# A change to a kernel

A Trainium2 kernel in Tile. Each change is traced through the code before it is run; then its result is given, and at the end why.

## The inputs

From the reference program:

~~~python
D_MODEL = 1024
BATCH = 1
SEQ = 512
DEPTH = 1
CHUNK = 64
Q_BLOCK = 128
N_MEM = 256
HEAD_DIM = 64
A_HEADS = 4
A_QK_DIM = HEAD_DIM
A_V_DIM = 2 * HEAD_DIM
B_HEADS = 8
B_DIM = HEAD_DIM
B_LEFT_CHUNKS = 8
B_BAND = B_LEFT_CHUNKS + 1
REL_CLIP = 128
C_HEADS = 4
C_DIM = 128
D_FF = 2816
ROPE_THETA = 10000.0
EPS = 1e-6
NEG = -1e30
N_BRANCH = 3
A_Q = A_HEADS * 2 * A_QK_DIM
A_V = A_HEADS * A_V_DIM
B_W = B_HEADS * B_DIM
C_W = C_HEADS * C_DIM
BRANCH_W = 512
IN_COLS = 2 * A_Q + A_V + 3 * B_W + C_W
kernel_name = "hybrid_streaming_diff_chunk_mem_layer"
_first_inputs = setup_inputs
_narrow_inputs = setup_inputs
~~~

The reference program's inputs, by name, type and shape:

~~~text
x: float32 [1, 512, 1024]
mem: float32 [1, 256, 1024]
ffn1_norm: float32 [1, 1024]
ffn1_wg: float32 [1, 1024, 2816]
ffn1_wu: float32 [1, 1024, 2816]
ffn1_wd: float32 [1, 2816, 1024]
mix_norm: float32 [1, 1024]
w_in: float32 [1, 1024, 3584]
a_q_norm: float32 [1, 64]
a_k_norm: float32 [1, 64]
a_lambda: float32 [1, 4, 64]
a_sub_norm: float32 [1, 128]
b_q_norm: float32 [1, 64]
b_k_norm: float32 [1, 64]
b_rel_bias: float32 [1, 8, 257]
mem_norm: float32 [1, 1024]
w_mem_kv: float32 [1, 1024, 1024]
c_q_norm: float32 [1, 128]
c_k_norm: float32 [1, 128]
w_gate: float32 [1, 1024, 3072]
b_gate: float32 [1, 3072]
w_branch: float32 [1, 3, 512, 1024]
w_out: float32 [1, 1024, 1024]
ffn2_norm: float32 [1, 1024]
ffn2_wg: float32 [1, 1024, 2816]
ffn2_wu: float32 [1, 1024, 2816]
ffn2_wd: float32 [1, 2816, 1024]
final_norm: float32 [1, 1024]
~~~

## The kernel

This version passes the check below.

~~~python
import math
from contextlib import ExitStack
import numpy as np
import concourse.bass as bass
import concourse.tile as tile
from concourse import mybir
from concourse.masks import make_identity
from concourse._compat import with_exitstack
F32 = mybir.dt.float32
F32R = mybir.dt.float32r
AF = mybir.ActivationFunctionType
ALU = mybir.AluOpType
AX = mybir.AxisListType
PSUM = bass.MemoryType.PSUM
P = 128
D = 1024
S = 512
NT = S // P
ND = D // P
DFF = 2816
NF = DFF // P
NM = 256
NMT = NM // P
EPS = 1e-6
NEG = -1e30
AHEAD = 600
PLAN_C0 = "p2 c.qt p2 c.sc p2 f4 c.sc2 p3 f2 c.qt f2 c.pt f4 c.pv"
PLAN_C = "c.sc f1 p2 u.ot c.ot p2 u.pt c.sc2 p2 u.qt p3 c.qt f1 u.sc f1 c.pt f1 u.pv f1 c.pv"
PLAN_A = "c.sc p2 c.ot c.sc2 p3 u.pt p2 u.qt u.ot p2 c.pt f2 u.sc f1 u.pv c.pv f3"
PLAN_B = "p5 u.pt p2 u.qt u.ot p2 f1 u.sc f1 u.pv f4"
PLAN_END = "p2 u.ot p1 u.pt p1 u.qt f1 u.sc f1 u.pv"
WARM = 32
CHUNKS = (4, 6, 6, 6)
HS = S // 2
LAMBDA_INIT = 0.8 - 0.6 * math.exp(-0.3 * 0)
C_SCALE = 128 ** -0.5
@with_exitstack
def layer_kernel(ctx: ExitStack, tc: tile.TileContext, a: dict, out: bass.AP):
    nc = tc.nc
    base = ctx.enter_context(tc.tile_pool(name="base", bufs=1))
    pp = ctx.enter_context(tc.tile_pool(name="pp", bufs=1, space=PSUM, reuse_waits="tile"))
    BANKS = {"s": 2, "g": 2, "p": 1, "o": 1, "t": 2}
    def f32(ap):
        return ap.bitcast(F32)
    def bank(tag):
        return pp.tile([P, 512], F32, tag=tag, name="ps_" + tag, bufs=BANKS[tag])
    turn = [0]
    def pair():
        tags = (("s", "s"), ("g", "g"), ("p", "o"))[turn[0] % 3]
        turn[0] += 1
        return [bank(t) for t in tags]
    def buf4k(name):
        return base.tile([P, 1024], F32, tag="raw", name=name, bufs=6)
    def split(raw, hi, lo, engine=None):
        nc.scalar.copy(out=hi, in_=raw)
        (engine or nc.vector).tensor_tensor(out=lo, in0=raw, in1=f32(hi), op=ALU.subtract)
    norm_pool = [None]
    def scratch(name):
        if isinstance(norm_pool[0], list):
            parts = norm_pool[0]
            parts.append(parts.pop(0))
            return parts[-1]
        pool, tag, bufs = norm_pool[0]
        return pool.tile([P, 1024], F32, tag=tag, name=name, bufs=bufs)
    def load(src, n):
        raw = buf4k("wraw")[:, :n]
        dst = raw
        if len(src.shape) == 3:
            dst = raw.rearrange("p (a b) -> p a b", a=src.shape[1])
        nc.sync.dma_start(out=dst, in_=src)
        return raw
    def weight(src, n, pool=None, tags=("whi", "wlo"), bufs=4, raw=None, engine=None):
        if raw is None:
            raw = load(src, n)
        hi, lo = ((pool or base).tile([P, 1024], F32R, tag=t, name=t, bufs=bufs)[:, :n] for t in tags)
        split(raw, hi, lo, engine)
        return hi, lo
    def mm3(ps, st, mv, first, last):
        nc.tensor.matmul(ps, lhsT=st[0], rhs=mv[0], start=first, stop=False)
        nc.tensor.matmul(ps, lhsT=st[0], rhs=mv[1], start=False, stop=False)
        return nc.tensor.matmul(ps, lhsT=st[1], rhs=mv[0], start=False, stop=last)
    def tiny(name, n=8, bufs=4):
        return base.tile([P, 8], F32, tag="y_" + name, name=name, bufs=bufs)[:, :n]
    def rsqrt(ms, who=""):
        n = ms.shape[-1]
        rs = tiny("rs" + who, n)
        nc.gpsimd.tensor_tensor(out=rs, in0=ms, in1=mhalf[:, :n], op=ALU.pow)
        return rs
    def rsqrt_mean(ss, n, inv, who):
        ms = tiny("ms" + who, n)
        nc.vector.tensor_scalar(out=ms, in0=ss, scalar1=inv, scalar2=EPS, op0=ALU.mult, op1=ALU.add)
        return rsqrt(ms, who)
    def load_gain(name):
        g = scratch("gain")
        nc.sync.dma_start(out=g, in_=a[name].partition_broadcast(P))
        return g[:, :512], g[:, 512:]
    def square_half(src, dump, ss):
        nc.scalar.activation(out=dump, in_=src, func=AF.Square, scale=1.0 / 32.0, accum_out=ss)
    def norm_half(xn, src, rs, gain, dh):
        d = slice(dh * 512, dh * 512 + 512)
        nc.vector.scalar_tensor_tensor(out=xn[:, d], in0=src[:, d], scalar=rs, in1=gain[dh],
                                       op0=ALU.mult, op1=ALU.mult)
    def transpose_half(xn, hh, hl, t, dh):
        ps = bank("t")
        for k in range(4):
            c = (dh * 4 + k) * P
            nc.tensor.transpose(ps[:, k * P:(k + 1) * P], xn[:, c:c + P], ident)
        cols = slice(t * P, (t + 1) * P)
        split(ps.rearrange("p (k t) -> p k t", k=4), hh[:, dh * 4:dh * 4 + 4, cols], hl[:, dh * 4:dh * 4 + 4, cols])
    def norm_T(src, ss, gain, h, t):
        ms = tiny("ms", 1)
        nc.vector.tensor_scalar(out=ms, in0=ss[:, 0:1], scalar1=EPS, scalar2=ss[:, 1:2], op0=ALU.add, op1=ALU.add)
        rs = rsqrt(ms)
        xn = scratch("xn")
        for dh in range(2):
            norm_half(xn, src, rs, gain, dh)
            transpose_half(xn, h[0], h[1], t, dh)
    def right_pool(name):
        return tc.tile_pool(name=name, bufs=1, side="right", reuse_waits="tile")
    def new_M(pool):
        mh, ml = (pool.tile([P, 7, 4, HS], F32R, name=n) for n in ("mhi", "mlo"))
        return {i: (mh[:, i - 1], ml[:, i - 1]) for i in range(1, 8)}
    quarters = [0]
    def quarter():
        quarters[0] += 1
        return base.tile([P, 1024], F32, tag=("w4", "kx")[quarters[0] % 2], name="quarter", bufs=2)
    def k4(ap):
        return ap.rearrange("p (k t) -> p k t", k=4)
    class Operands:
        def __init__(self, M, raw):
            self.M, self.raw = M, raw
        def rows(self, src, ss, gain, t):
            ms = tiny("ms", 1)
            nc.vector.tensor_scalar(out=ms, in0=ss[:, 0:1], scalar1=EPS, scalar2=ss[:, 1:2], op0=ALU.add, op1=ALU.add)
            rs = rsqrt(ms)
            xn = scratch("xn")
            for dh in range(2):
                norm_half(xn, src, rs, gain, dh)
                ps = bank("t")
                for k in range(4):
                    c = (dh * 4 + k) * P
                    nc.tensor.transpose(ps[:, k * P:(k + 1) * P], xn[:, c:c + P], ident)
                nc.scalar.copy(out=self.raw[dh][:, :, t * P:(t + 1) * P], in_=k4(ps))
            self.combine(t)
        def combine(self, t):
            M, (r0, r1) = self.M, self.raw
            sub = nc.vector.tensor_tensor
            cols, first = slice(t * P, (t + 1) * P), slice(t % 2 * P, (t % 2 + 1) * P)
            def part(i, raw, c):
                split(raw, M[i][0][:, :, c], M[i][1][:, :, c])
            if t < 2:
                part(1, r0[:, :, cols], cols)
                part(2, r1[:, :, cols], cols)
                return
            if t == 2:
                self.t1, self.t2 = k4(quarter()), k4(quarter())
            t1, t2 = self.t1, self.t2
            sub(out=t1[:, :, first], in0=r0[:, :, cols], in1=r0[:, :, first], op=ALU.subtract)
            sub(out=t2[:, :, first], in0=r1[:, :, cols], in1=t1[:, :, first], op=ALU.subtract)
            part(6, t2[:, :, first], first)
            if t == 3:
                lo, hi = slice(0, HS), slice(HS, S)
                split(t1, *M[5])
                t3, t4 = k4(quarter()), k4(quarter())
                sub(out=t3, in0=r1[:, :, hi], in1=r0[:, :, hi], op=ALU.subtract)
                split(t3, *M[7])
                sub(out=t4, in0=r1[:, :, lo], in1=t2, op=ALU.subtract)
                split(t4, *M[4])
                split(r1[:, :, hi], *M[3])
    def squares(src):
        ss = tiny("ss", 2)
        dump = scratch("sq")
        for dh in range(2):
            d = slice(dh * 512, dh * 512 + 512)
            square_half(src[:, d], dump[:, d], ss[:, dh:dh + 1])
        return ss
    Mp = right_pool("M1")
    M1 = new_M(Mp.__enter__())
    memp = tc.tile_pool(name="memp", bufs=1, reuse_waits="tile")
    norm_pool[0] = (memp.__enter__(), "norm", 3)
    x_dram = nc.dram_tensor("x_mid", (S, D), F32, kind="Internal").ap()
    x_sb = base.tile([P, NT, D], F32, tag="xy", name="x_sb")
    x_v = a["x"].rearrange("(t p) d -> p t d", p=P)
    w1_raw = []
    for t in range(NT):
        nc.sync.dma_start(out=x_sb[:, t, :], in_=x_v[:, t, :])
        if t == 0:
            gain1 = load_gain("ffn1_norm")
        elif t < 3:
            w1_raw.append(load(a["ffn1_w1"][0, t - 1], 1024))
    ident = base.tile([P, P], F32, name="ident")
    make_identity(nc, ident)
    identr = base.tile([P, P], F32R, name="identr")
    nc.vector.tensor_copy(out=identr, in_=ident)
    mhalf = base.tile([P, 8], F32, name="mhalf")
    nc.vector.memset(mhalf, -0.5)
    warm = bank("s")
    for _ in range(WARM):
        nc.tensor.transpose(warm[:, 0:P], ident, ident)
    def add_rows(x_sb, acc, t, dh, scale, after=None, after_half=None, sss={}):
        d = slice(dh * 512, dh * 512 + 512)
        nc.vector.scalar_tensor_tensor(out=x_sb[:, t, d], in0=acc, scalar=scale, in1=x_sb[:, t, d],
                                       op0=ALU.mult, op1=ALU.add)
        if after:
            if dh == 0:
                sss[t] = tiny("sst", 2)
            square_half(x_sb[:, t, d], acc, sss[t][:, dh:dh + 1])
            if dh == 1:
                after(t, sss[t])
            elif after_half:
                after_half(t)
    def add_product(x_sb, stat, nk, w, scale, after, rest_tags):
        chunks = [(k, 2) for k in range(0, nk, 2)]
        ntail = 3
        for dh in range(2):
            d = slice(dh * 512, dh * 512 + 512)
            acc = pair() + pair()
            def chunk(c, *where):
                k0, n = c
                src = w[k0 * P:(k0 + n) * P, d].rearrange("(k p) d -> p k d", p=P)
                return weight(src, n * 512, *where)
            def mms(t, c, wc):
                k0, n = c
                for k in range(n):
                    mm3(acc[t], stat(k0 + k, t), (wc[0][:, k * 512:k * 512 + 512], wc[1][:, k * 512:k * 512 + 512]),
                        k0 + k == 0, k0 + k == nk - 1)
            for c in chunks[:-ntail]:
                wc = chunk(c)
                for t in range(NT):
                    mms(t, c, wc)
            where = [(base, rest_tags, 2)] * 2 + [()]
            rest = [(c, chunk(c, *wh)) for c, wh in zip(chunks[-ntail:], where)]
            for t in range(NT):
                for c, wc in rest:
                    mms(t, c, wc)
                add_rows(x_sb, acc[t], t, dh, scale, after)
    class Job:
        def __init__(self, prep, run, blocks=1):
            self.prep, self.run, self.blocks = prep, run, blocks
    def run_jobs(jobs, ring):
        made = alive = 0
        for n, job in enumerate(jobs):
            while made < len(jobs) and (made <= n or alive + jobs[made].blocks <= ring):
                alive += jobs[made].blocks
                jobs[made].got = jobs[made].prep() if jobs[made].prep else None
                made += 1
            with tc.manual_schedule(engines={mybir.EngineType.PE}):
                job.run(job.got)
            alive -= job.blocks
    def ffn(pre, x_sb, M, fp, after, raws=None, before_last=None, after_half=None):
        w1 = a[pre + "_w1"]
        wd = a[pre + "_wd"]
        RING = 6
        spot = [0]
        def block(raw):
            spot[0] += 1
            if spot[0] % RING < 4:
                return weight(None, 1024, raw=raw)
            return weight(None, 1024, fp, ("fhi", "flo"), RING - 4, raw=raw)
        def mm7(ps, blk, m, first):
            for j in range(2):
                c = slice(j * HS, (j + 1) * HS)
                for k in range(4):
                    o = slice((j * 4 + k) * P, (j * 4 + k + 1) * P)
                    st, mv = tuple(w[:, o] for w in blk), tuple(v[:, k, :] for v in M[m])
                    for n, (x, y) in enumerate(((st[0], mv[0]), (st[0], mv[1]), (st[1], mv[0]))):
                        nc.tensor.matmul(ps[:, c], lhsT=x, rhs=y, start=first and j + k + n == 0,
                                         stop=k == 3 and n == 2, skip_group_check=True)
        class Item:
            def __init__(self, ft, G, g0, raws):
                self.ft, self.G, self.g0 = ft, G, g0
                self.raws = list(raws or [])
                self.pr = [None, None]
            def raw(self, i):
                while len(self.raws) <= i:
                    n = len(self.raws)
                    self.raws.append(load(w1[self.ft + n // 2, n % 2], 1024))
                return self.raws[i]
            def prep(self, p):
                add = nc.vector.tensor_tensor
                if p == 1:
                    return block(self.raw(0))
                if p == 2:
                    return block(self.raw(1))
                if p == 6:
                    self.s1, self.s2 = quarter(), quarter()
                    add(out=self.s1, in0=self.raw(2), in1=self.raw(3), op=ALU.add)
                    add(out=self.s2, in0=self.s1, in1=self.raw(0), op=ALU.subtract)
                    return block(self.s2)
                if p == 5:
                    got = block(self.s1)
                    self.s4 = quarter()
                    add(out=self.s4, in0=self.raw(1), in1=self.s2, op=ALU.subtract)
                    return got
                if p == 7:
                    s3 = quarter()
                    add(out=s3, in0=self.raw(0), in1=self.raw(2), op=ALU.subtract)
                    return block(s3)
                if p == 4:
                    return block(self.raw(3))
                return block(self.s4)
            def snap(self):
                v = fp.tile([P, 512], F32, tag="snap", name="snap", bufs=3)
                nc.scalar.copy(out=v, in_=self.y)
                return v
            def plus(self, ps, v):
                c = fp.tile([P, 512], F32, tag="cc", name="cc", bufs=3)
                nc.vector.tensor_tensor(out=c, in0=ps, in1=v, op=ALU.add)
                return c
            def gated(self, c, f, th):
                if self.pr[f] is None:
                    self.pr[f] = fp.tile([P, S], F32, tag="pr", name="pr", bufs=3)
                    self.n = 0
                sg = fp.tile([P, HS], F32, tag="sg", name="sg", bufs=2)
                nc.scalar.activation(out=sg, in_=c[:, :HS], func=AF.Silu)
                pr, cols = self.pr[f], slice(th * HS, (th + 1) * HS)
                nc.vector.tensor_tensor(out=pr[:, cols], in0=sg, in1=c[:, HS:], op=ALU.mult)
            def done(self, f):
                split(self.pr[f], *(v[:, self.g0 + f, :] for v in self.G))
            def run(self, p, blk):
                if p == 1:
                    self.y = bank("s")
                    mm7(self.y, blk, 1, True)
                    self.p1 = self.snap()
                elif p == 2:
                    x = bank("g")
                    mm7(x, blk, 2, True)
                    self.gated(self.plus(x, self.p1), 0, 0)
                elif p == 6:
                    mm7(self.y, blk, 6, False)
                    self.u2 = self.snap()
                elif p == 5:
                    self.z = bank("p" if self.ft // 2 % 2 else "o")
                    mm7(self.z, blk, 5, True)
                elif p == 7:
                    mm7(self.y, blk, 7, False)
                    self.u3 = self.snap()
                    self.gated(self.plus(self.z, self.u3), 1, 1)
                elif p == 4:
                    mm7(self.y, blk, 4, False)
                    self.gated(self.y, 1, 0)
                    self.done(1)
                else:
                    mm7(self.z, blk, 3, False)
                    self.gated(self.plus(self.z, self.u2), 0, 1)
                    self.done(0)
        def product(item, p):
            return Job(lambda: item.prep(p), lambda blk: item.run(p, blk))
        ft = 0
        for n, nf in enumerate(CHUNKS):
            last = n == len(CHUNKS) - 1
            G = [fp.tile([P, 6, S], F32R, tag=t, name=t) for t in ("gh", "gl")]
            items = [Item(ft + i, G, i, raws if ft + i == 0 else None) for i in range(0, nf, 2)]
            w = wd[ft * P:(ft + nf) * P, :]
            order = []
            if ft == 0:
                order += [(items[0], 1), (items[0], 2), (items[1], 1), (items[1], 2)]
            else:
                order += [(items[0], 1), (items[0], 2)]
            for i, item in enumerate(items):
                order += [(item, 6), (item, 5), (item, 7)]
                if i + 1 < len(items) and not (ft == 0 and i == 0):
                    order += [(items[i + 1], 1)]
                if ft == 0 and i == 0:
                    order += [(item, 4), (item, 3)]
                elif i + 1 < len(items):
                    order += [(item, 4), (item, 3), (items[i + 1], 2)]
            jobs = [product(*o) for o in order]
            end = [product(items[-1], 4), product(items[-1], 3)]
            z, other = ("p", "o") if (ft + nf) // 2 % 2 == 0 else ("o", "p")
            for dh in range(2):
                d = slice(dh * 512, dh * 512 + 512)
                acc = []
                def chunk(k, d=d):
                    return weight_block(w[k * P:(k + 2) * P, d].rearrange("(k p) d -> p k d", p=P))
                def weight_block(src):
                    return block(load(src, 1024))
                def mms(t, k0, wc, acc, G=G, nf=nf):
                    for k in range(k0, k0 + 2):
                        o = slice((k - k0) * 512, (k - k0) * 512 + 512)
                        mm3(acc[t], tuple(g[:, k, t * P:(t + 1) * P] for g in G), (wc[0][:, o], wc[1][:, o]),
                            k == 0, k == nf - 1)
                def banks(acc, dh=dh, z=z, other=other):
                    acc.extend(bank(t) for t in (("g", "g", "s", other) if dh == 0 else ("s", z, "g", "g")))
                if dh == 0 or not last:
                    def run(wc, k, acc=acc, mms=mms, banks=banks, nf=nf, dh=dh, last=last):
                        if k == 0:
                            banks(acc)
                        for t in range(NT):
                            mms(t, k, wc, acc)
                            if k == nf - 2:
                                add_rows(x_sb, acc[t], t, dh, 0.5, after if last else None, after_half)
                    for k in range(0, nf, 2):
                        jobs.append(Job(lambda k=k, chunk=chunk: chunk(k), lambda wc, k=k, run=run: run(wc, k)))
                        if dh == 0 and k == 0:
                            jobs += end
                else:
                    run_jobs(jobs, RING)
                    jobs = []
                    if before_last:
                        before_last()
                    banks(acc)
                    ws = [chunk(k) for k in range(0, nf, 2)]
                    for t in range(NT):
                        for i, wc in enumerate(ws):
                            mms(t, 2 * i, wc, acc)
                        add_rows(x_sb, acc[t], t, dh, 0.5, after)
            run_jobs(jobs, RING)
            ft += nf
    def new_G_as_raw(fp):
        return [fp.tile([P, 6, S], F32R, tag=t, name=t).bitcast(F32)[:, 0:4, :] for t in ("gh", "gl")]
    fpool = tc.tile_pool(name="ffn1", bufs=1, reuse_waits="tile")
    fp = fpool.__enter__()
    ops = Operands(M1, new_G_as_raw(fp))
    for t in range(NT):
        ops.rows(x_sb[:, t, :], squares(x_sb[:, t, :]), gain1, t)
    mix_in = {}
    def mem_rows():
        Mp.__exit__(None, None, None)
        mix_in["h2p"] = right_pool("h2p")
        p = mix_in["h2p"].__enter__()
        mix_in["h"] = tuple(p.tile([P, ND, S], F32R, name=n) for n in ("hh", "hl"))
        mix_in["mTp"] = right_pool("mTp")
        p = mix_in["mTp"].__enter__()
        mix_in["mT"] = [p.tile([P, ND, NM], F32R, name=n) for n in ("mh", "ml")]
        gain = load_gain("mem_norm")
        for t in range(NMT):
            mt = scratch("mt")
            nc.sync.dma_start(out=mt, in_=a["mem"][t * P:(t + 1) * P, :])
            norm_T(mt, squares(mt), gain, mix_in["mT"], t)
    def row_mix(t, ss):
        if t == 0:
            mix_in["g"] = load_gain("mix_norm")
        norm_T(x_sb[:, t, :], ss, mix_in["g"], mix_in["h"], t)
        nc.sync.dma_start(out=x_dram[t * P:(t + 1) * P, :], in_=x_sb[:, t, :])
    ffn("ffn1", x_sb, M1, fp, row_mix, raws=w1_raw, before_last=mem_rows)
    h2, mT = mix_in["h"], mix_in["mT"]
    fpool.__exit__(None, None, None)
    memp.__exit__(None, None, None)
    memp = tc.tile_pool(name="memw", bufs=1, reuse_waits="tile")
    mem_pool = memp.__enter__()
    def heads(ap, n):
        return ap.rearrange("p (h d) -> p h d", h=n)
    def rows_product(acc, actT, w, c0, **where):
        for c in range(4):
            wc = weight(w[c * 256:(c + 1) * 256, c0:c0 + 512].rearrange("(k p) n -> p k n", p=P), 1024, **where)
            for t, ps in enumerate(acc):
                for j in range(2):
                    k, o = 2 * c + j, slice(j * 512, j * 512 + 512)
                    mm3(ps, tuple(m[:, k, t * P:(t + 1) * P] for m in actT), (wc[0][:, o], wc[1][:, o]),
                        k == 0, k == ND - 1)
        return acc
    def head_norm(src, dst, sq):
        nh, hd = src.shape[1], src.shape[2]
        nc.scalar.activation(out=sq, in_=src, func=AF.Square)
        ss = tiny("hss", nh)
        nc.vector.tensor_reduce(out=ss, in_=sq, axis=AX.X, op=ALU.add)
        rs = rsqrt_mean(ss, nh, 1.0 / hd, "h")
        nc.vector.tensor_tensor(out=dst, in0=src, in1=rs.unsqueeze(2).broadcast_to([P, nh, hd]), op=ALU.mult)
    def norm4(ps, yn, sq, gain):
        head_norm(heads(ps, 4), heads(yn, 4), heads(sq, 4))
        v = heads(yn, 4)
        nc.vector.tensor_tensor(out=v, in0=v, in1=gain.unsqueeze(1).broadcast_to([P, 4, 128]), op=ALU.mult)
        return yn
    def heads_T(yn, dst, cols):
        ps = bank("t")
        for h in range(4):
            nc.tensor.transpose(ps[:, h * P:(h + 1) * P], yn[:, h * P:(h + 1) * P], ident)
        split(heads(ps, 4), dst[0][:, :, cols], dst[1][:, :, cols])
    mem_w = dict(pool=mem_pool, tags=("mwh", "mwl"), bufs=2)
    gck, gcq = (mem_pool.tile([P, P], F32, name="gc" + n) for n in "kq")
    for g, n in ((gck, "k"), (gcq, "q")):
        nc.sync.dma_start(out=g, in_=a[f"c_{n}_norm"].partition_broadcast(P))
    mkT = [base.tile([P, 4, NM], F32R, tag="w4", name=n, bufs=2) for n in ("mkh", "mkl")]
    mk_ps = rows_product([bank("s") for _ in range(NMT)], mT, a["w_mem_kv"], 0, **mem_w)
    for t in range(NMT):
        yn = mem_pool.tile([P, 512], F32, tag="mk", name="mk", bufs=3)
        sq = mem_pool.tile([P, 512], F32, tag="mk", name="mksq", bufs=3)
        heads_T(norm4(mk_ps[t], yn, sq, gck), mkT, slice(t * P, (t + 1) * P))
    cq_ps = rows_product([bank(t) for t in ("p", "g", "g", "o")], h2, a["w_in"], 3072)
    y_sb = base.tile([P, ND, S], F32, tag="xy", name="y_sb")
    c_rows = y_sb[:, ND - NT:, :]
    for t in range(NT):
        sq = mem_pool.tile([P, 512], F32, tag="mk", name="cqsq", bufs=3)
        norm4(cq_ps[t], c_rows[:, t, :], sq, gcq)
    lam = mem_pool.tile([P, 512], F32, tag="mk", name="lam", bufs=3)
    la = lam[:, 0:256].rearrange("p (u v d) -> p u v d", u=2, v=2)
    nc.sync.dma_start(out=la, in_=a["a_lambda"].rearrange("(u v) d -> u v d", u=2).partition_broadcast(P))
    lp = heads(lam[:, 256:384], 2)
    nc.vector.tensor_tensor(out=lp, in0=la[:, :, 0, :], in1=la[:, :, 1, :], op=ALU.mult)
    le = base.tile([P, 4], F32, name="le")
    nc.vector.tensor_reduce(out=le[:, 0:2], in_=lp, axis=AX.X, op=ALU.add)
    nc.scalar.activation(out=le[:, 0:2], in_=le[:, 0:2], func=AF.Exp)
    nlam = le[:, 2:3]
    nc.vector.tensor_scalar(out=nlam, in0=le[:, 1:2], scalar1=-LAMBDA_INIT, scalar2=le[:, 0:1],
                            op0=ALU.add, op1=ALU.subtract)
    mv_ps = rows_product([bank("s") for _ in range(NMT)], mT, a["w_mem_kv"], 512, **mem_w)
    mv = base.tile([P, NMT, 512], F32, tag="kx", name="mv", bufs=2)
    for t in range(NMT):
        nc.scalar.copy(out=mv[:, t, :], in_=mv_ps[t])
    memp.__exit__(None, None, None)
    mix_in["mTp"].__exit__(None, None, None)
    norm_pool[0] = (base, "raw", 6)
    mix_o = tc.tile_pool(name="mixo", bufs=1, reuse_waits="tile")
    mo = mix_o.__enter__()
    mix = tc.tile_pool(name="mix", bufs=1, reuse_waits="tile")
    mp = mix.__enter__()
    def bcast(name, src, n):
        g = mp.tile([P, n], F32, name=name)
        nc.sync.dma_start(out=g, in_=src.partition_broadcast(P))
        return g
    gsub = bcast("gsub", a["a_sub_norm"], 128)
    nc.vector.tensor_scalar(out=gsub, in0=gsub, scalar1=1.0 - LAMBDA_INIT, scalar2=None, op0=ALU.mult)
    gb = mp.tile([P, 2, 64], F32, name="gb")
    ga = mp.tile([P, 2, 64], F32, name="ga")
    for g, pre in ((ga, "a"), (gb, "b")):
        nc.sync.dma_start(out=g[:, 0, :], in_=a[pre + "_q_norm"].partition_broadcast(P))
        nc.sync.dma_start(out=g[:, 1, :], in_=a[pre + "_k_norm"].partition_broadcast(P))
        nc.vector.tensor_scalar(out=g[:, 0, :], in0=g[:, 0, :], scalar1=0.125, scalar2=None, op0=ALU.mult)
    cg = mp.tile([P, NT, 2, 64], F32, name="cg")
    sg = mp.tile([P, NT, 2, 64], F32, name="sg")
    rope = a["rope"].rearrange("(t p) c j -> p t c j", p=P)
    for c in range(2):
        nc.sync.dma_start(out=cg[:, :, c, :], in_=rope[:, :, 0, :])
        nc.sync.dma_start(out=sg[:, :, c, :], in_=rope[:, :, 1, :])
        nc.gpsimd.tensor_tensor(out=cg[:, :, c, :], in0=cg[:, :, c, :],
                                in1=ga[:, c, :].unsqueeze(1).broadcast_to([P, NT, 64]), op=ALU.mult)
        for hf in range(2):
            o, i = slice(hf * 32, hf * 32 + 32), slice(32 - hf * 32, 64 - hf * 32)
            nc.gpsimd.tensor_tensor(out=sg[:, :, c, o], in0=sg[:, :, c, o],
                                    in1=ga[:, c, i].unsqueeze(1).broadcast_to([P, NT, 32]), op=ALU.mult)
    hb = mp.tile([P, 24], F32, name="hb")
    with nc.allow_non_contiguous_dma(reason="3072 words, once"):
        nc.sync.dma_start(out=hb, in_=a["b_gate"].rearrange("(n p) -> p n", p=P))
    nc.vector.tensor_scalar(out=hb, in0=hb, scalar1=0.5, scalar2=None, op0=ALU.mult)
    def p_tile(name):
        return mp.tile([P, 512], F32, tag="p", name=name, bufs=4)
    def pT_tile(name):
        return mp.tile([P, 512], F32, tag="pT", name=name, bufs=2)
    def proj_rows(ps, chunks, t, n):
        cols = slice(t * P, (t + 1) * P)
        for k in range(ND):
            w = chunks[k // 2]
            o = slice((k % 2) * n, (k % 2) * n + n)
            mm3(ps[:, :n], (h2[0][:, k, cols], h2[1][:, k, cols]), (w[0][:, o], w[1][:, o]), k == 0, k == ND - 1)
            yield
    def new_oT(name):
        return (mo.tile([P, 4, S], F32R, tag="oh", name=name + "h", bufs=2),
                mo.tile([P, 4, S], F32R, tag="ol", name=name + "l", bufs=2))
    def p_transposed(pt, n):
        ps = bank("t")
        for j in range(n):
            nc.tensor.transpose(ps[:, j * P:(j + 1) * P], pt[:, j * P:(j + 1) * P], ident)
        pT = pT_tile("pT")
        nc.scalar.copy(out=pT[:, :n * P], in_=ps[:, :n * P])
        return pT
    class MemStep:
        def __init__(self, i):
            self.i = i
            self.qs = slice(i * P, (i + 1) * P)
        def qt(self):
            self.cq = [mp.tile([P, 4, P], F32R, tag="gt", name=n, bufs=2) for n in ("cqh", "cql")]
            heads_T(c_rows[:, self.i, :], self.cq, slice(0, P))
        def sc(self):
            self.sum = tiny("csum", 4)
            self.pts = []
            self.scores(0)
        def sc2(self):
            self.scores(1)
        def scores(self, hp):
            s_ps = bank("g")
            sv = heads(s_ps, 2)
            for j in range(2):
                h = 2 * hp + j
                mm3(sv[:, j, :], tuple(v[:, h, :] for v in self.cq), (mkT[0][:, h, :], mkT[1][:, h, :]), True, True)
            nm = tiny("nm", 2)
            nc.vector.tensor_reduce(out=nm, in_=sv, axis=AX.X, op=ALU.max, negate=True)
            nc.vector.tensor_scalar(out=nm, in0=nm, scalar1=C_SCALE, scalar2=None, op0=ALU.mult)
            pt = p_tile("p")
            for j in range(2):
                h = 2 * hp + j
                nc.scalar.activation(out=heads(pt, 2)[:, j, :], in_=sv[:, j, :], func=AF.Exp, scale=C_SCALE,
                                     bias=nm[:, j:j + 1], accum_out=self.sum[:, h:h + 1])
            self.pts.append(pt)
        def pt(self):
            self.pT = [p_transposed(pt, 4) for pt in self.pts]
        def pv(self):
            self.o = bank("s")
            for hp, pT in enumerate(self.pT):
                for j in range(4):
                    h, m = 2 * hp + j // NMT, j % NMT
                    hs = slice(h * P, (h + 1) * P)
                    nc.tensor.matmul(self.o[:, hs], lhsT=pT[:, j * P:(j + 1) * P], rhs=mv[:, m, hs],
                                     start=m == 0, stop=m == NMT - 1)
            nc.vector.reciprocal(out=self.sum, in_=self.sum)
            self.ot_sb = c_rows[:, self.i, :]
            nc.vector.tensor_tensor(out=heads(self.ot_sb, 4), in0=heads(self.o, 4),
                                    in1=self.sum.unsqueeze(2).broadcast_to([P, 4, P]), op=ALU.mult)
        def ot(self):
            ps = bank("t")
            for h in range(4):
                nc.tensor.transpose(ps[:, h * P:(h + 1) * P], self.ot_sb[:, h * P:(h + 1) * P], ident)
            split(heads(ps, 4), oc[0][:, :, self.qs], oc[1][:, :, self.qs])
    class Unit:
        def __init__(self, u):
            self.u, self.isa = u, u < 4
            self.ws = None
        def start(self):
            self.ws = [weight(a["w_u"][self.u, c], 768) for c in range(4)]
            self.qk = mo.tile([P, 4, S], F32R, tag="qk", name="qk", bufs=2)
            self.kx = base.tile([P, 2, S], F32R, tag="kx", name="kx", bufs=2)
            self.v = mp.tile([P, NT, P], F32, tag="vt", name="vt", bufs=2)
            if not self.isa:
                self.wb = base.tile([P, 2, 512], F32, tag="w4", name="wb", bufs=2)
                for c in range(2):
                    nc.sync.dma_start(out=self.wb[:, c, :], in_=a["relb"][(self.u - 4) * 2 + c])
                nc.gpsimd.memset(self.wb[0:64, :, 448:512], NEG)
    class UnitStep:
        def __init__(self, unit, i):
            self.un, self.i = unit, i
            self.qs = slice(i * P, (i + 1) * P)
        def proj(self):
            un, t = self.un, self.i
            if t == 0:
                un.start()
            ps = bank("p")
            yield from proj_rows(ps, un.ws, t, 384)
            with tc.high_priority(offset=AHEAD):
                x = heads(ps[:, 0:256], 4)
                sq = mp.tile([P, 4, 64], F32, tag="squ", name="squ", bufs=2)
                nc.scalar.activation(out=sq, in_=x, func=AF.Square)
                nc.scalar.copy(out=un.v[:, t, :], in_=ps[:, 256:384])
                ss = tiny("hss", 4)
                nc.vector.tensor_reduce(out=ss, in_=sq, axis=AX.X, op=ALU.add)
                rs = rsqrt_mean(ss, 4, 1.0 / 64, "h")
                y2 = mp.tile([P, 4, 64], F32, tag="y2", name="y2", bufs=2)
                xq, y2q = (v.rearrange("p (g c) d -> p g c d", g=2) for v in (x, y2))
                def rep(tab):
                    return tab.unsqueeze(2).broadcast_to([P, 2, 2, tab.shape[-1]])
                if un.isa:
                    yb = mp.tile([P, 4, 64], F32, tag="yb", name="yb", bufs=2)
                    ybq = yb.rearrange("p (g c) d -> p g c d", g=2)
                    for hf in range(2):
                        o, i = slice(hf * 32, hf * 32 + 32), slice(32 - hf * 32, 64 - hf * 32)
                        nc.vector.tensor_tensor(out=ybq[:, :, :, o], in0=xq[:, :, :, i], in1=rep(sg[:, t, :, o]),
                                                op=ALU.mult)
                    nc.vector.tensor_tensor(out=y2q, in0=xq, in1=rep(cg[:, t, :, :]), op=ALU.mult)
                    nc.vector.tensor_tensor(out=y2, in0=y2, in1=yb, op=ALU.add)
                else:
                    nc.vector.tensor_tensor(out=y2q, in0=xq, in1=rep(gb), op=ALU.mult)
                nc.vector.tensor_tensor(out=y2, in0=y2, in1=rs.unsqueeze(2).broadcast_to([P, 4, 64]), op=ALU.mult)
                hl = mp.tile([P, 4, 3, 64], F32R, tag="hl3", name="hl3", bufs=2)
                nc.scalar.copy(out=hl[:, :, 0, :], in_=y2)
                nc.vector.tensor_tensor(out=hl[:, :, 1, :], in0=y2, in1=f32(hl[:, :, 0, :]), op=ALU.subtract)
                nc.scalar.copy(out=hl[:, 2:4, 2, :], in_=y2[:, 2:4, :])
            self.hl = hl
        def qt(self):
            un, hl, qs = self.un, self.hl, self.qs
            p1 = bank("t")
            for c in range(4):
                nc.tensor.transpose(p1[:, c * P:(c + 1) * P].bitcast(F32R),
                                    hl[:, c, 0:2, :].rearrange("p a b -> p (a b)"), identr)
            nc.scalar.copy(out=un.qk[:, :, qs], in_=heads(p1, 4))
            p2 = bank("t")
            for c in range(2):
                nc.tensor.transpose(p2[:, c * P:(c + 1) * P].bitcast(F32R),
                                    hl[:, 2 + c, 1:3, :].rearrange("p a b -> p (a b)"), identr)
            nc.vector.tensor_copy(out=un.kx[:, :, qs], in_=heads(p2[:, 0:256], 2))
        def sc(self):
            un, i, qs = self.un, self.i, self.qs
            nk = (i + 1) * P
            self.pts = []
            self.sum = tiny("sum", 2)
            for c in range(2):
                s_ps = bank("s")
                q = un.qk[:, c, qs]
                for j, k in enumerate((un.qk[:, 2 + c, :nk], un.kx[:, c, :nk])):
                    out_ = s_ps[:, :nk]
                    if i == 0:
                        k, out_ = k.unsqueeze(1).broadcast_to([P, 2, P]), heads(s_ps[:, :256], 2)
                    nc.tensor.matmul(out_, lhsT=q, rhs=k, start=j == 0, stop=j == 1)
                pt = p_tile("p")[:, :nk]
                self.pts.append(pt)
                nm = tiny("nm", 1)
                src = s_ps[:, :nk]
                if un.isa:
                    nc.vector.memset(s_ps[0:64, nk - 64:nk], NEG)
                else:
                    nc.vector.tensor_tensor(out=pt, in0=src, in1=un.wb[:, c, 512 - nk:512], op=ALU.add)
                    src = pt
                nc.vector.tensor_reduce(out=nm, in_=src, axis=AX.X, op=ALU.max, negate=True)
                nc.scalar.activation(out=pt, in_=src, func=AF.Exp, bias=nm, accum_out=self.sum[:, c:c + 1])
            self.rr = tiny("rr", 2)
            nc.vector.reciprocal(out=self.rr, in_=self.sum)
            if un.isa:
                cf = tiny("cf", 1)
                nc.vector.tensor_scalar(out=cf, in0=self.rr[:, 1:2], scalar1=self.sum[:, 0:1], scalar2=nlam,
                                        op0=ALU.mult, op1=ALU.mult)
                p0, p1 = self.pts
                nc.vector.scalar_tensor_tensor(out=p0, in0=p1, scalar=cf, in1=p0, op0=ALU.mult, op1=ALU.add)
                self.pts = [p0]
        def pt(self):
            self.pT = [p_transposed(pt, self.i + 1) for pt in self.pts]
        def pv(self):
            un, i = self.un, self.i
            self.o = o = bank("o")
            for c, pT in enumerate(self.pT):
                vs = slice(0, 128) if un.isa else slice(c * 64, c * 64 + 64)
                for j in range(i + 1):
                    nc.tensor.matmul(o[:, vs], lhsT=pT[:, j * P:(j + 1) * P], rhs=un.v[:, j, vs],
                                     start=j == 0, stop=j == i)
            self.ot_sb = ot = mp.tile([P, P], F32, tag="ot", name="ot", bufs=3)
            o, rr = o[:, 0:P], self.rr
            if un.isa:
                ss = tiny("oss", 1)
                nc.scalar.activation(out=ot, in_=o, func=AF.Square, scale=rr[:, 0:1], accum_out=ss)
                rs = rsqrt_mean(ss, 1, 1.0 / P, "o")
                nc.vector.tensor_tensor(out=rs, in0=rs, in1=rr[:, 0:1], op=ALU.mult)
                nc.vector.scalar_tensor_tensor(out=ot, in0=o, scalar=rs, in1=gsub, op0=ALU.mult, op1=ALU.mult)
            else:
                nc.vector.tensor_tensor(out=heads(ot, 2), in0=heads(o, 2),
                                        in1=rr.unsqueeze(2).broadcast_to([P, 2, 64]), op=ALU.mult)
        def ot(self):
            un = self.un
            ps = self.o[:, P:2 * P]
            nc.tensor.transpose(ps, self.ot_sb, ident)
            split(ps, *(v[:, un.u % 4, self.qs] for v in oTs[un.u // 4]))
    def weight_blocks(src):
        for c in range(src.shape[0]):
            raw = load(src[c], 768)
            hi = mp.tile([P, 768], F32R, tag="fh", name="fh", bufs=2)
            lo = mp.tile([P, 768], F32R, tag="fl", name="fl", bufs=2)
            split(raw, hi, lo)
            for j in range(6):
                yield hi[:, j * P:(j + 1) * P], lo[:, j * P:(j + 1) * P]
    def gate(n, d, ws, dst):
        ps = bank("g")
        for k in range(ND):
            mm3(ps, next(ws), (h2[0][:, k, :], h2[1][:, k, :]), k == 0, k == ND - 1)
            if k == ND - 1:
                nc.scalar.activation(out=dst, in_=ps, func=AF.Tanh, scale=0.5, bias=hb[:, n * ND + d:n * ND + d + 1])
            yield
    def branch(d, ws, oT, g, first, done):
        ps = bank("g")
        for k in range(4):
            mm3(ps, next(ws), tuple(v[:, k, :] for v in oT), k == 0, k == 3)
            if k == 3:
                y = y_sb[:, d, :]
                nc.vector.scalar_tensor_tensor(out=g, in0=g, scalar=1.0, in1=ps, op0=ALU.add, op1=ALU.mult)
                if not first:
                    nc.gpsimd.tensor_tensor(out=y, in0=y, in1=g, op=ALU.add)
                if done:
                    done(d)
            yield
    def gates_first(n):
        ws = weight_blocks(a["w_gf"])
        for d in range(ND):
            yield from gate(n, d, ws, y_sb[:, d, :])
        for d in range(ND):
            yield from branch(d, ws, oc, y_sb[:, d, :], True, None)
    def gate_pieces(n, done=None):
        ws = weight_blocks(a["w_gb"][n])
        for d0 in range(0, ND, 2):
            gts = [mp.tile([P, S], F32, tag="gt", name="gt", bufs=2) for _ in range(2)]
            for j, gt in enumerate(gts):
                yield from gate(n, d0 + j, ws, gt)
            for j, gt in enumerate(gts):
                yield from branch(d0 + j, ws, oTs[n], gt, False, done)
    def advance(gen, n):
        for _ in range(n):
            next(gen, None)
    oc = new_oT("oc")
    oTs = []
    nxt = {"c": {"qt": "sc", "sc": "sc2", "sc2": "pt", "pt": "pv", "pv": "ot"},
           "u": {"qt": "sc", "sc": "pt", "pt": "pv", "pv": "ot"}}
    todo = {(kind, stage): [] for kind in "cu" for stage in ("qt", "sc", "sc2", "pt", "pv", "ot")}
    def due(kind, stage):
        most = 1 if stage == "qt" and kind == "c" else NT
        steps = todo[kind, stage][:most]
        del todo[kind, stage][:most]
        for st in steps:
            with tc.high_priority(offset=AHEAD):
                getattr(st, stage)()
            if stage in nxt[kind]:
                todo[kind, nxt[kind][stage]].append(st)
    def born(kind, step):
        todo[kind, "qt"].append(step)
    def run(step, plan):
        work = {"p": step.proj() if step else fill, "f": fill}
        for item in plan.split():
            if "." in item:
                due(*item.split("."))
            else:
                advance(work[item[0]], int(item[1:]))
        if step:
            born("u", step)
    yT = []
    def y_done(d):
        if d == 0:
            yT.append(new_oT("y"))
        if d == 4:
            yT.append([mo.tile([P, 4, S], F32R, tag="qk", name=n, bufs=2) for n in ("yh", "yl")])
        yh, yl = (v[:, d % 4, :] for v in yT[d // 4])
        nc.scalar.mul(out=yh, in_=y_sb[:, d, :], mul=0.5)
        nc.vector.scalar_tensor_tensor(out=yl, in0=y_sb[:, d, :], scalar=0.5, in1=f32(yh),
                                       op0=ALU.mult, op1=ALU.subtract)
    def fillers():
        yield from gates_first(2)
        yield from gate_pieces(0)
        yield from gate_pieces(1, y_done)
    with tc.manual_schedule(engines={mybir.EngineType.PE}):
        for i in range(NT):
            born("c", MemStep(i))
        fill = fillers()
        for u in range(8):
            un = Unit(u)
            for i in range(NT):
                if u in (0, 4) and i == 2:
                    oTs.append(new_oT("o" + "ab"[u // 4]))
                run(UnitStep(un, i), (PLAN_C0 if i == 0 else PLAN_C) if u == 0 else PLAN_A if u < 4 else PLAN_B)
        for _ in range(3):
            run(None, PLAN_END)
        for _ in fill:
            pass
    mix.__exit__(None, None, None)
    mix_in["h2p"].__exit__(None, None, None)
    Mp = right_pool("M2")
    rawp = right_pool("raw2")
    M2 = new_M(Mp.__enter__())
    rp = rawp.__enter__()
    ops = Operands(M2, [rp.tile([P, 4, S], F32, name=n) for n in ("raw0", "raw1")])
    x_sb = base.tile([P, NT, D], F32, tag="xy", name="x_sb")
    for t in range(NT):
        nc.sync.dma_start(out=x_sb[:, t, :], in_=x_dram[t * P:(t + 1) * P, :])
    ffn_in = {}
    def row_ffn(t, ss):
        if t == 0:
            parts = [mo.tile([P, NT, 512], F32, tag=tag, name="norms", bufs=2) for tag in ("oh", "ol")]
            parts = [v.rearrange("p a b -> p (a b)")[:, o:o + 1024] for v in parts for o in (0, 1024)]
            norm_pool[0] = parts[:1]
            ffn_in["g"] = load_gain("ffn2_norm")
            norm_pool[0] = parts[1:]
        ops.rows(x_sb[:, t, :], ss, ffn_in["g"], t)
    add_product(x_sb, lambda k, t: tuple(v[:, k % 4, t * P:(t + 1) * P] for v in yT[k // 4]), ND, a["w_out"], 1.0,
                row_ffn, ("kx", "w4"))
    norm_pool[0] = (base, "raw", 6)
    rawp.__exit__(None, None, None)
    mix_o.__exit__(None, None, None)
    fpool = tc.tile_pool(name="ffn2", bufs=1, reuse_waits="tile")
    fp = fpool.__enter__()
    gf = []
    def row_half(t):
        if t == 0:
            gf.extend(load_gain("final_norm"))
        v = x_sb[:, t, :512]
        nc.gpsimd.tensor_tensor(out=v, in0=v, in1=gf[0], op=ALU.mult)
    def row_out(t, ss):
        ms = tiny("ms", 1)
        nc.vector.tensor_scalar(out=ms, in0=ss[:, 0:1], scalar1=EPS, scalar2=ss[:, 1:2], op0=ALU.add, op1=ALU.add)
        rs = rsqrt(ms)
        xn = scratch("xn")
        nc.scalar.mul(out=xn[:, :512], in_=x_sb[:, t, :512], mul=rs)
        nc.sync.dma_start(out=out[t * P:(t + 1) * P, :512], in_=xn[:, :512])
        norm_half(xn, x_sb[:, t, :], rs, gf, 1)
        nc.scalar.dma_start(out=out[t * P:(t + 1) * P, 512:], in_=xn[:, 512:])
    ffn("ffn2", x_sb, M2, fp, row_out, after_half=row_half)
    fpool.__exit__(None, None, None)
    Mp.__exit__(None, None, None)
def _rope_table():
    half = 32
    inv = np.float32(10000.0) ** (-np.arange(half, dtype=np.float32) / np.float32(half))
    ang = np.arange(S, dtype=np.float32)[:, None] * inv.astype(np.float32)[None, :]
    c, s = np.cos(ang).astype(np.float32), np.sin(ang).astype(np.float32)
    return np.ascontiguousarray(np.stack([np.concatenate([c, c], 1), np.concatenate([-s, s], 1)], 1))
def _layout(inputs):
    f = {k: np.asarray(v) for k, v in inputs.items()}
    c = np.ascontiguousarray
    r = {"x": c(f["x"][0]), "mem": c(f["mem"][0]), "rope": _rope_table()}
    for k in ("ffn1_norm", "mix_norm", "a_q_norm", "a_k_norm", "a_lambda", "a_sub_norm", "b_q_norm", "b_k_norm",
              "mem_norm", "w_mem_kv", "c_q_norm", "c_k_norm", "b_gate", "w_out", "ffn2_norm", "final_norm", "w_in",
              "ffn1_wd", "ffn2_wd"):
        r[k] = c(f[k][0])
    for pre in ("ffn1", "ffn2"):
        w = np.stack([f[pre + "_wg"][0], f[pre + "_wu"][0]])
        w = w.reshape(2, 2, 4, P, NF, P).transpose(4, 1, 3, 0, 2, 5)
        r[pre + "_w1"] = c(w).reshape(NF, 2, P, ND * P)
    w = f["w_in"][0][:, :3072].reshape(4, 2, P, 2, 3, 4, P)
    w = w.transpose(3, 5, 0, 2, 1, 4, 6)
    r["w_u"] = c(w).reshape(8, 4, P, 768)
    w = f["w_gate"][0].reshape(ND, P, 3, ND, P).transpose(2, 3, 1, 0, 4)
    b = f["w_branch"][0].reshape(3, 4, P, ND, P).transpose(0, 3, 2, 1, 4)
    pairs = [v[:2].reshape(2, ND // 2, 2, P, -1).transpose(0, 1, 3, 2, 4).reshape(2, ND // 2, P, -1) for v in (w, b)]
    wgb = np.concatenate(pairs, axis=3).reshape(2, ND // 2, P, 4, 768)
    r["w_gb"] = c(wgb.transpose(0, 1, 3, 2, 4)).reshape(2, 2 * ND, P, 768)
    wgf = np.concatenate([v[2].transpose(1, 0, 2, 3).reshape(P, -1) for v in (w, b)], axis=1)
    r["w_gf"] = c(wgf.reshape(P, 2 * ND, 768).transpose(1, 0, 2))
    idx = np.minimum(np.arange(P)[:, None] - np.arange(512)[None, :] + 384, 128) + 128
    r["relb"] = c(f["b_rel_bias"][0][:, idx])
    return r
def kernel(**inputs):
    import concourse.bacc as bacc
    from concourse.bass_utils import run_bass_kernel_spmd
    nc = bacc.Bacc("TRN2", target_bir_lowering=False, num_devices=1, dynamic_dma_scratch_size=1024)
    arrays, aps = {}, {}
    for name, v in _layout(inputs).items():
        arrays[f"in_{name}"] = v
        aps[name] = nc.dram_tensor(f"in_{name}", v.shape, mybir.dt.from_np(v.dtype), kind="ExternalInput").ap()
    out = nc.dram_tensor("out", (S, D), F32, kind="ExternalOutput").ap()
    with tile.TileContext(nc, schedule_with_timeline_sim=True) as tc:
        layer_kernel(tc, aps, out)
    r = run_bass_kernel_spmd(nc, [arrays], core_ids=[0])
    return r.results[0]["out"].reshape(1, S, D)
~~~

## The check

Each version is built for the chip and then run in the instruction-level simulator with its race detector on. The run must end, and the outputs must be finite and agree with the reference within bounds. A version can fail by a data race, a semaphore race, a deadlock, NaN or inf, wrong values, a read of memory that it has not written, or a refusal by the build. The simulator fills memory that was never written with NaN and refuses most reads of bytes that still belong to an earlier tile. Tile gives a tile its slot at its first write; tiles of one tag take their slots in the order in which the code first writes them, while other ready work may be reordered; a deadlock over slots is found when the kernel is built.

## Change 1, to the kernel above

~~~diff
--- before.py
+++ after.py
@@ -24,7 +24,7 @@
 EPS = 1e-6
 NEG = -1e30
 AHEAD = 600
-PLAN_C0 = "p2 c.qt p2 c.sc p2 f4 c.sc2 p3 f2 c.qt f2 c.pt f4 c.pv"
+PLAN_C0 = "p4 c.qt p5 f8 c.sc f4 c.sc2 f2 c.qt f2 c.pt f4 c.pv"
 PLAN_C = "c.sc f1 p2 u.ot c.ot p2 u.pt c.sc2 p2 u.qt p3 c.qt f1 u.sc f1 c.pt f1 u.pv f1 c.pv"
 PLAN_A = "c.sc p2 c.ot c.sc2 p3 u.pt p2 u.qt u.ot p2 c.pt f2 u.sc f1 u.pv c.pv f3"
 PLAN_B = "p5 u.pt p2 u.qt u.ot p2 f1 u.sc f1 u.pv f4"
@@ -472,6 +472,10 @@
     for g, n in ((gck, "k"), (gcq, "q")):
         nc.sync.dma_start(out=g, in_=a[f"c_{n}_norm"].partition_broadcast(P))
     mkT = [base.tile([P, 4, NM], F32R, tag="w4", name=n, bufs=2) for n in ("mkh", "mkl")]
+    mv_ps = rows_product([bank("s") for _ in range(NMT)], mT, a["w_mem_kv"], 512, **mem_w)
+    mv = base.tile([P, NMT, 512], F32, tag="kx", name="mv", bufs=2)
+    for t in range(NMT):
+        nc.scalar.copy(out=mv[:, t, :], in_=mv_ps[t])
     mk_ps = rows_product([bank("s") for _ in range(NMT)], mT, a["w_mem_kv"], 0, **mem_w)
     for t in range(NMT):
         yn = mem_pool.tile([P, 512], F32, tag="mk", name="mk", bufs=3)
@@ -494,10 +498,6 @@
     nlam = le[:, 2:3]
     nc.vector.tensor_scalar(out=nlam, in0=le[:, 1:2], scalar1=-LAMBDA_INIT, scalar2=le[:, 0:1],
                             op0=ALU.add, op1=ALU.subtract)
-    mv_ps = rows_product([bank("s") for _ in range(NMT)], mT, a["w_mem_kv"], 512, **mem_w)
-    mv = base.tile([P, NMT, 512], F32, tag="kx", name="mv", bufs=2)
-    for t in range(NMT):
-        nc.scalar.copy(out=mv[:, t, :], in_=mv_ps[t])
     memp.__exit__(None, None, None)
     mix_in["mTp"].__exit__(None, None, None)
     norm_pool[0] = (base, "raw", 6)
~~~

### Trace

1. The hunks, in order.
 - `PLAN_C0` becomes `"p4 c.qt p5 f8 c.sc f4 c.sc2 f2 c.qt f2 c.pt f4 c.pv"`. It alters the PE trace order of run 0 and how far `fill` advances. It touches banks "p", "t", "g", "s", and tags "gt", "p", "pT", "fh", "fl", "oh", "ol".
 - The `mv_ps`/`mv` block is inserted before `mk_ps`: "s" banks, "mwh"/"mwl", one "kx" slot.
 - The same block is removed after `nlam`.

2. Does the moved block still read written data? `mT` comes from `mem_rows` and `mem_w` is defined just above. The two "s" banks are emptied by `nc.scalar.copy(out=mv[:, t, :], in_=mv_ps[t])` before `mk_ps` takes them again. Closed.

3. Does the earlier `mv` block a "kx" slot? The FFN quarters are finished. Between the new and old positions only "w4", "mk", "xy" and "raw"-type tiles are taken. Unit 0's `kx` takes the other slot, and unit 1's takes the slot of `mv`, whose last reader is `pv` of MemStep 3 in run 3, before `start` of unit 1 in run 4. Closed, with no byte growth.

4. Does projection still end in run 0? `proj_rows` yields 8 times and the tail runs on the ninth `next`. Old: 2+2+2+3 = 9. New: 4+5 = 9. Closed.

5. Filler count in run 0. Old: 4+2+2+4 = 12. New: 8+4+2+2+4 = 20, so 8 more. "g" banks: `f8` completes gate 0, `c.sc` takes the next bank, `f4` opens gate 1, and `c.sc2` takes the bank that the softmax of `sc` releases. The final `f4` leaves gate 2 half done; the old plan left gate 1 half done. At most one gate is open beside one score bank, so there is no cycle.

6. Could gates overwrite `c_rows = y_sb[:, ND - NT:, :]`? Gate d writes `y_sb[:, d, :]` on advance 8(d+1), so gate 4 writes on advance 40. `PLAN_C` has five `f1`, so runs 1–3 reach 20+15 = 35. MemStep 0 has `ot` in run 1, steps 1 and 2 in runs 2 and 3, step 3 in run 4 at `c.ot`, before that run's `f2`. Advance 40 follows it. Closed; `oc` is read only from advance 65.

7. When is `oTs[0]` first read? `gates_first` takes 64+32 = 96 advances. `gate_pieces(0)` spends 97–112 on two gates, then `branch` begins at 113. `mm3(ps, next(ws), tuple(v[:, k, :] for v in oT), ...)` reads row k over all 512 columns: k=0 at 113, k=3 at 116.

8. When is `oTs[0]` complete? A step born at the end of run r gets `qt` and `sc` in r+1. Because `u.pt` precedes `u.sc` in a plan, `pt` and `pv` come in r+2 and `ot` in r+3. Unit 3, i=3 is run 15, so its `ot`, the `split` into `v[:, 3, 384:512]`, is traced in run 18.

9. Advances before that. `PLAN_A` has 2+1+3 = 6 and runs 4–15 give 72. `PLAN_B` has 1+1+4 = 6 for runs 16 and 17.
 - Old: 27+72 = 99, then 105, then 111. `u.ot` in run 18 precedes its fillers, so 113 comes later.
 - New: 35+72 = 107, then 113, then 119. Advance 116 falls in run 17.

10. Is every part missing at 116? Run 17 has `u.ot` for run 14 before its fillers, so columns 0:384 of row 3 exist. Columns 384:512 do not: the PE order is manual, `high_priority` cannot move a later trace before an earlier read, and dependencies are recorded from trace order. The later `split` becomes a write after this read. So the k=3 matmuls of d=0 read bytes of the "oh"/"ol" tiles that nobody has written under that name.

11. Does this deadlock instead? The read waits only for earlier writers of the tile, and the write of run 18 waits for the read. No cycle follows, nor an unordered pair.

12. The same shift at `oTs[1]`: its first branch is advance 209, with k=3 at 212. Runs 16–31 reach 203. `PLAN_END` draws fillers for "p" also, 6 each, so two give 215 before the last `ot` in the third. Old count: 207, then `p2` reaches 209, reading only k=0 before `u.ot`. The new order reads unit 7's last block too early as well.

13. Weighing: the moved `mv` block is sound. The eight extra fillers overrun a margin of one advance (111 against 113), on every schedule, since trace order fixes it. The forecast is a read of the unwritten last 128 columns of row 3 of `oTs[0]`, in memory that is either never written or left by earlier pools. NaN in the result would only be its consequence.

Verdict before the run: it reads memory that it has not written, or goes out of bounds (chance of passing: 3 in 100).

### Result

The version read memory that it had not written, or went out of bounds.

~~~text
RuntimeError: Attempt to read data for sbuf tensor oah_4936 (id: 670) accessed memory that's potentially conflicting with
  - mwl_4276 (line 75, id: 549)
~~~

## Trying a fix

Steps 9 and 10 found it, and step 12 its twin: `oah_4936` (id 670) is the high half of `oTs[0]`, read before its last `split`; the conflicting `mwl_4276` (id 549) is the earlier `mwl` weight tile. `PLAN_A` must give back enough fillers for both branches.

~~~diff
--- before.py
+++ after.py
@@ -27,5 +27,5 @@
 PLAN_C0 = "p4 c.qt p5 f8 c.sc f4 c.sc2 f2 c.qt f2 c.pt f4 c.pv"
 PLAN_C = "c.sc f1 p2 u.ot c.ot p2 u.pt c.sc2 p2 u.qt p3 c.qt f1 u.sc f1 c.pt f1 u.pv f1 c.pv"
-PLAN_A = "c.sc p2 c.ot c.sc2 p3 u.pt p2 u.qt u.ot p2 c.pt f2 u.sc f1 u.pv c.pv f3"
+PLAN_A = "c.sc p2 c.ot c.sc2 p3 u.pt p2 u.qt u.ot p2 c.pt f2 u.sc f1 u.pv c.pv f2"
 PLAN_B = "p5 u.pt p2 u.qt u.ot p2 f1 u.sc f1 u.pv f4"
 PLAN_END = "p2 u.ot p1 u.pt p1 u.qt f1 u.sc f1 u.pv"
~~~

Twelve runs now draw 5: 95 after run 15 and 107 after run 17, below 113. Run 31 ends at 191, and 205 precede the last `u.ot`, below 209. The risk is lag: `oc` must be read through advance 96 before `oTs[1]` takes its slot in run 19, and run 16 reaches 101. Advance 40 still follows the last `c.ot`. No bytes are added, so a second fault is unlikely. Chance of passing: 93 in 100.

The patched version passed the check.

The pass bears out the count and cures the fault by tracing both branches after the writes they read; the patched version was not run on a chip. It gives up one filler in each `PLAN_A` run. "`PLAN_A` must give back" is too strong: three `f1` fewer in `PLAN_C` would by count also do (110 after run 17, 208 before the last `u.ot`). The moved `mv` block was not tested alone.

## Why change 1 failed

The rule comes from the code and the check: `branch` for `oTs[n]` must be traced after the last `ot` that fills the row it reads. Before the change only the filler counts kept that order, 111 and 209 drawn before the two last `ot` calls. A chip would be harmed as well: `manual_schedule` keeps the early matmul ahead of the transpose that feeds the write, so stale bytes enter the product (not run).

The trace in hindsight. Steps 7 to 10 decided it.

Step 3 is false in "only "w4", "mk", "xy" and "raw"-type tiles": `whi`, `wlo`, `mwh`, `mwl`, `le` and small statistics tiles are also taken between. No "kx" tile is among them, so its closure holds.

Step 13 is false in "a margin of one advance (111 against 113)". Advance 113 reads row 0, long complete; the deciding read is 116, so the old count had four advances to spare there. At the second branch it had two, 209 against the read at 212.

Step 12's second overrun recounts correctly. The patched version, at 191 after run 31, draws 205 before the last `ot` and does not have it. The failing result does not show it separately.

To carry over. When a plan string changes how many generator pieces a run draws, sum the draws through every later run and compare the number of the first piece that reads each row of a shared tile with the count drawn by the time that row's last write is traced, including draws earlier in the same run.
